# A change to a kernel

A Trainium2 kernel in Tile for eight cores. Each change is traced through the code before it is run; then its result is given, and at the end why.

## The inputs

From the reference program:

~~~python
D_MODEL = 1024
BATCH = 1
SEQ = 2048
DEPTH = 1
HEAD_DIM = 128
DN_HEADS = D_MODEL // 256
DN_WIDTH = DN_HEADS * HEAD_DIM
CONV_WIDTH = 4
CHUNK = 64
SWA_GROUPS = ((128, 1), (512, 4), (2048, 16))
N_GROUPS = 3
SWA_HEADS = D_MODEL // 256
SWA_WIDTH = SWA_HEADS * HEAD_DIM
ROPE_DIM = HEAD_DIM // 4
ROPE_THETA = 500000.0
N_BRANCHES = 2
EPS = 1e-6
NEG_INF = -1e30
IN_SIZES = (3 * DN_WIDTH, DN_WIDTH, DN_HEADS, DN_HEADS,
            N_GROUPS * SWA_WIDTH, N_GROUPS * SWA_WIDTH, N_GROUPS * SWA_WIDTH, SWA_WIDTH,
            N_BRANCHES * D_MODEL)
IN_COLS = sum(IN_SIZES)
kernel_name = "hybrid_gated_deltanet_dilated_swa_block"
_drawn_inputs = setup_float32
def setup_float32(seed: int = 0) -> dict:
    key = jax.random.key(0)
    ks = jax.random.split(key, 13)
    f32 = jnp.float32
    x = jax.random.normal(ks[0], (BATCH, SEQ, D_MODEL), f32)
    norm_w = 1.0 + 0.02 * jax.random.normal(ks[1], (DEPTH, D_MODEL), f32)
    w_in = jax.random.normal(ks[2], (DEPTH, D_MODEL, IN_COLS), f32) * D_MODEL ** -0.5
    conv_w = jax.random.normal(ks[3], (DEPTH, CONV_WIDTH, 1, 3 * DN_WIDTH), f32) * CONV_WIDTH ** -0.5
    dn_a_log = jnp.log(jax.random.uniform(ks[4], (DEPTH, DN_HEADS), f32, 1.0, 16.0))
    dn_dt_bias = 0.1 * jax.random.normal(ks[5], (DEPTH, DN_HEADS), f32)
    dn_norm_w = 1.0 + 0.02 * jax.random.normal(ks[6], (DEPTH, HEAD_DIM), f32)
    q_norm_w = 1.0 + 0.02 * jax.random.normal(ks[7], (DEPTH, N_GROUPS, HEAD_DIM), f32)
    k_norm_w = 1.0 + 0.02 * jax.random.normal(ks[8], (DEPTH, N_GROUPS, HEAD_DIM), f32)
    w_branch_dn = jax.random.normal(ks[9], (DEPTH, DN_WIDTH, D_MODEL), f32) * DN_WIDTH ** -0.5
    w_branch_swa = jax.random.normal(ks[10], (DEPTH, SWA_WIDTH, D_MODEL), f32) * SWA_WIDTH ** -0.5
    w_out = jax.random.normal(ks[11], (DEPTH, D_MODEL, D_MODEL), f32) * D_MODEL ** -0.5
    return {"x": x, "norm_w": norm_w, "w_in": w_in, "conv_w": conv_w, "dn_a_log": dn_a_log,
            "dn_dt_bias": dn_dt_bias, "dn_norm_w": dn_norm_w, "q_norm_w": q_norm_w, "k_norm_w": k_norm_w,
            "w_branch_dn": w_branch_dn, "w_branch_swa": w_branch_swa, "w_out": w_out}
def setup_float32(seed=0):
    import zlib
    import numpy as np
    out = dict(_drawn_inputs(seed))
    spreads = {}
    factors = {'norm_w': 5.165,
     'dn_a_log': 3.44,
     'dn_dt_bias': 8.0,
     'dn_norm_w': 8.0,
     'q_norm_w': 8.0,
     'k_norm_w': 8.0}
    for name, (base, spread) in spreads.items():
        noise = np.random.default_rng([zlib.crc32(name.encode()), seed]).standard_normal(out[name].shape)
        drawn = base * np.exp(spread * noise) if base else spread * noise
        out[name] = __import__('jax').numpy.asarray(drawn.astype(out[name].dtype))
    for name, factor in factors.items():
        out[name] = (out[name] * factor).astype(out[name].dtype)
    return out
def setup_inputs():
    return {k: jnp.asarray(v).astype(jnp.bfloat16) for k, v in setup_float32(0).items()}
~~~

## The kernel

This version passes the check below. Parts that the changes do not touch are left out, as marked.

~~~python
import numpy as np
import ml_dtypes
import concourse.bass as bass
import concourse.tile as tile
from concourse import mybir
BF = mybir.dt.bfloat16
F32 = mybir.dt.float32
ALU = mybir.AluOpType
AF = mybir.ActivationFunctionType
AX = mybir.AxisListType
GROUPS = [list(range(8))]
NEG = -1e30
SCALE = 128.0 ** -0.5
EPS = 1e-6
C_Q, C_K, C_V, C_Z, C_BA = 0, 512, 1024, 1536, 2048
C_SQ, C_SK, C_SV, C_SZ, C_G = 2056, 3592, 5128, 6664, 7176
def input_shard_spec():
    return {}
def _constants():
    bf = ml_dtypes.bfloat16
    p = np.arange(128)[:, None]
    f = np.arange(128)[None, :]
    parts = {}
    parts["ident"] = (p == f).astype(np.float32)
    prev = np.where(f >= p, 0.0, NEG)
    own = np.where(f <= p, 0.0, NEG)
    parts["mask"] = np.concatenate([prev, own], 1)
    parts["ltm"] = np.where(f >= p, 0.0, NEG)
    for s in (1, 2, 4, 8, 16, 32, 64):
        m = -((p // (2 * s) == f // (2 * s)) & ((p // s) % 2 == 1) & ((f // s) % 2 == 0)).astype(np.float32)
        parts["nm%d" % s] = m
        if s == 1:
            parts["nmT1"] = m.T
    sel = np.zeros((128, 8, 128), np.float32)
    for k in range(8):
        sel[k, k, :] = 0.5
    parts["sel"] = sel.reshape(128, 1024)
    offs, o = {}, 0
    for k, v in parts.items():
        offs[k] = (o, v.shape[1])
        o += v.shape[1]
    cb = np.concatenate(list(parts.values()), 1).astype(bf)
    parts32 = {}
    parts32["identf"] = (p == f).astype(np.float32)
    parts32["tri"] = (p <= f).astype(np.float32)
    parts32["ones"] = np.ones((128, 128), np.float32)
    parts32["pair"] = (p // 2 == np.arange(64)[None, :]).astype(np.float32)
    parts32["par"] = (p % 2 == np.arange(2)[None, :]).astype(np.float32)
    parts32["nhalf"] = np.full((128, 16), -0.5, np.float32)
    parts32["half"] = np.full((128, 8), 0.5, np.float32)
    offs32, o = {}, 0
    for k, v in parts32.items():
        offs32[k] = (o, v.shape[1])
        o += v.shape[1]
    cf = np.concatenate(list(parts32.values()), 1).astype(np.float32)
    inv = 500000.0 ** (-np.arange(0, 32, 2, dtype=np.float64) / 32)
    pc = np.zeros((8, 128, 97), np.float32)
    pm = np.zeros((8, 128, 256), np.float32)
    for c in range(8):
        for t in range(3):
            pos = (c * 256 - 128 + t * 128 + np.arange(128)) % 2048
            ang = (pos[:, None].astype(np.float32) * inv[None, :].astype(np.float32)).astype(np.float64)
            pc[c, :, t * 32:t * 32 + 16] = np.cos(ang)
            pc[c, :, t * 32 + 16:t * 32 + 32] = np.sin(ang)
        pc[c, :, 96] = 0.0 if c == 0 else 1.0
        pm[c] = np.concatenate([prev if c > 0 else np.full((128, 128), NEG), own], 1)
    return cb, offs, cf, offs32, pc, pm.astype(bf)
def kernel(tc, ins, outs):
# ... lines 69 to 71 left out
    cb_d = nc.inline_tensor(cb_np, name="tab_bf")
    cf_d = nc.inline_tensor(cf_np, name="tab_f32")
    pc_d = nc.inline_tensor(pc_np, name="tab_core")
    pm_d = nc.inline_tensor(pm_np, name="tab_mask")
    pid = nc.partition_id()
    x_in = ins["x"]
# ... lines 78 to 84 left out
    ):
        def ps(tag, shape=(128, 512), dt=F32, name="ps"):
            return pp.tile(list(shape), dt, tag=tag, name=name, bufs={"pj": 3, "dn": 2, "at": 3}[tag])
        xt = bp.tile([128, 3, 1024], BF, name="xt")
        cb = cp.tile([128, cb_np.shape[1]], BF, name="cb")
        cf = cp.tile([128, cf_np.shape[1]], F32, name="cf")
        pc = cp.tile([128, 97], F32, name="pc")
        pm = cp.tile([128, 256], BF, name="pm")
        rows = cp.tile([63, 128], BF, name="rows")
        nc.sync.dma_start(out=cb[:, 0:128], in_=cb_d[:, 0:128])
        nc.sync.dma_start(out=xt[:, 1:3, :], in_=x_in[0, bass.ds(pid * 256, 256), :].rearrange("(t p) d -> p t d", p=128))
        nc.sync.dma_start(out=xt[:, 0, :], in_=x_in[0, bass.ds(((pid + 7) % 8) * 256 + 128, 128), :])
        nc.scalar.dma_start(out=rows[0:8, :], in_=ins["norm_w"][0].rearrange("(k p) -> k p", p=128))
        nc.scalar.dma_start(out=rows[8:56, :], in_=ins["conv_w"][0, :, 0, :].rearrange("j (c p) -> (j c) p", p=128))
        nc.scalar.dma_start(out=rows[56:57, :], in_=ins["dn_norm_w"][:, :])
        nc.scalar.dma_start(out=rows[57:60, :], in_=ins["q_norm_w"][0])
        nc.scalar.dma_start(out=rows[60:63, :], in_=ins["k_norm_w"][0])
        nc.scalar.dma_start(out=cf[:], in_=cf_d[:, :])
        nc.scalar.dma_start(out=pc[:], in_=pc_d[bass.ds(pid, 1), :, :].rearrange("o p f -> (o p) f"))
        nc.scalar.dma_start(out=cb[:, 128:], in_=cb_d[:, 128:])
        nc.scalar.dma_start(out=pm[:], in_=pm_d[bass.ds(pid, 1), :, :].rearrange("o p f -> (o p) f"))
        w32 = cp.tile([128, 2, 3, 32], BF, name="w32")
        nc.scalar.dma_start(out=w32[:, 0], in_=ins["q_norm_w"][0][:, 0:32].partition_broadcast(128))
        nc.scalar.dma_start(out=w32[:, 1], in_=ins["k_norm_w"][0][:, 0:32].partition_broadcast(128))
        dnp = cp.tile([128, 2, 4], BF, name="dnp")
        nc.scalar.dma_start(out=dnp[:, 0], in_=ins["dn_a_log"][0].partition_broadcast(128))
        nc.scalar.dma_start(out=dnp[:, 1], in_=ins["dn_dt_bias"][0].partition_broadcast(128))
        def CB(k, rows_=128):
            o, n = OB[k]
            return cb[0:rows_, o:o + n]
        def CF(k, rows_=128):
            o, n = OF[k]
            return cf[0:rows_, o:o + n]
        ident = CB("ident")
        def wload(c0, n, eng=None):
            w = wp.tile([128, 8, 512], BF, name="w", tag="w")
            (eng or nc.sync).dma_start(out=w[:, :, 0:n], in_=w_in[:, :, c0:c0 + n])
            return w
        wba = cp.tile([128, 8, 8], BF, name="wba")
        nc.sync.dma_start(out=wba[:], in_=w_in[:, :, C_BA:C_BA + 8])
        def rstd(dst, ss, scale, eps, n):
            tmp = sp.tile([128, n], F32, name="rs_tmp", tag="rs_tmp%d" % n)
            nc.vector.tensor_scalar(out=tmp[:], in0=ss, scalar1=scale, scalar2=eps, op0=ALU.mult, op1=ALU.add)
            nc.gpsimd.tensor_tensor(out=dst, in0=tmp[:], in1=CF("nhalf")[:, 0:n], op=ALU.pow)
        pw_ps = ps("at", (128, 64), BF)
        nc.tensor.transpose(pw_ps[:, 0:63], rows[:], ident[0:63, 0:63])
        pw = cp.tile([128, 63], F32, name="pw")
        nc.vector.tensor_copy(out=pw[:], in_=pw_ps[:, 0:63])
        junk = cp.tile([128, 128], BF, name="junk")
        xsq = bp.tile([128, 3072], BF, name="xsq", tag="gz1")
        xss = cp.tile([128, 3], F32, name="xss")
        xr = cp.tile([128, 3], F32, name="xr")
        for t in (1, 2, 0):
            nc.scalar.activation(out=xsq[:, 0:1024], in_=xt[:, t, :], func=AF.Square, accum_out=xss[:, t:t + 1])
        rstd(xr[:], xss[:], 1.0 / 1024, EPS, 3)
        nc.vector.tensor_tensor(out=xr[:, 0:1], in0=xr[:, 0:1], in1=pc[:, 96:97], op=ALU.mult)
        dx = cp.tile([128, 3, 128], BF, name="dx")
        for t in range(3):
            nc.vector.tensor_scalar(out=dx[:, t, :], in0=ident, scalar1=xr[:, t:t + 1], scalar2=None, op0=ALU.mult)
        hT = bp.tile([128, 8, 384], BF, name="hT", tag="hT")
        for k in range(8):
            hp = ps("at")
            for t in range(3):
                nc.tensor.matmul(hp[:, t * 128:(t + 1) * 128], lhsT=xt[:, t, k * 128:(k + 1) * 128], rhs=dx[:, t, :], start=True, stop=True)
            if k % 2:
                nc.scalar.activation(out=hT[:, k, :], in_=hp[:, 0:384], func=AF.Copy, scale=pw[:, k:k + 1])
            else:
                nc.vector.tensor_scalar(out=hT[:, k, :], in0=hp[:, 0:384], scalar1=pw[:, k:k + 1], scalar2=None, op0=ALU.mult)
        rtab = bp.tile([128, 2, 3, 3, 2, 32], F32, name="rtab", tag="rt")
# ... lines 154 to 164 left out
        weff = cp.tile([128, 3], F32, name="weff")
        nc.vector.tensor_tensor(out=weff[:], in0=pw[:, 57:60], in1=pw[:, 60:63], op=ALU.mult)
        nc.vector.memset(weff[0:32, :], 1.0)
        def own(k, t):
            return hT[:, k, 128 + t * 128:256 + t * 128]
        ba_ps = ps("at", (128, 2, 8))
# ... lines 171 to 174 left out
        ba = sc.tile([128, 2, 8], F32, name="ba")
        nc.vector.tensor_copy(out=ba[:], in_=ba_ps[:])
        th = sc.tile([128, 2, 4], F32, name="th")
        nc.scalar.activation(out=th[:], in_=ba[:, :, 0:4], func=AF.Tanh, scale=0.5)
        beta = sc.tile([128, 8], F32, name="beta")
        nc.vector.tensor_scalar(out=beta[:], in0=th[:].rearrange("p a b -> p (a b)"), scalar1=0.5, scalar2=0.5, op0=ALU.mult, op1=ALU.add)
        sb = sc.tile([128, 8], F32, name="sb")
        nc.gpsimd.tensor_tensor(out=sb[:], in0=beta[:], in1=CF("half"), op=ALU.pow)
        ea = sc.tile([128, 4], F32, name="ea")
        nc.scalar.activation(out=ea[:], in_=dnp[:, 0, :], func=AF.Exp)
        av = sc.tile([128, 2, 4], F32, name="av")
        nc.vector.tensor_tensor(out=av[:], in0=ba[:, :, 4:8], in1=dnp[:, 1:2, :].broadcast_to([128, 2, 4]), op=ALU.add)
        an = sc.tile([128, 2, 4], F32, name="an")
        nc.vector.scalar_tensor_tensor(out=an[:], in0=av[:], scalar=-1.0, in1=av[:], op0=ALU.mult, op1=ALU.min)
        ex = sc.tile([128, 2, 4], F32, name="ex")
        nc.scalar.activation(out=ex[:], in_=an[:], func=AF.Exp)
        ln = sc.tile([128, 2, 4], F32, name="ln")
        nc.scalar.activation(out=ln[:], in_=ex[:], func=AF.Ln, bias=1.0)
        spl = sc.tile([128, 2, 4], F32, name="spl")
        nc.vector.scalar_tensor_tensor(out=spl[:], in0=av[:], scalar=0.0, in1=ln[:], op0=ALU.max, op1=ALU.add)
        g0_ = sc.tile([128, 2, 4], F32, name="g0_")
        nc.vector.tensor_tensor(out=g0_[:], in0=spl[:], in1=ea[:].unsqueeze(1).broadcast_to([128, 2, 4]), op=ALU.mult)
        gg = sc.tile([128, 2, 4], F32, name="gg")
        nc.vector.tensor_scalar(out=gg[:], in0=g0_[:], scalar1=-1.0, scalar2=-110.0, op0=ALU.mult, op1=ALU.max)
        with tc.sbuf_pool(name="dnw", bufs=2) as dp:
            diag = dp.tile([128, 48, 128], BF, name="diag", bufs=1)
            for j in range(48):
                nc.gpsimd.tensor_scalar(out=diag[:, j, :], in0=ident, scalar1=pw[:, 8 + j:9 + j], scalar2=0.0, op0=ALU.mult, op1=ALU.add)
            rawT = dp.tile([128, 12, 259], BF, name="rawT", bufs=1)
# ... lines 204 to 214 left out
            for t in range(2):
                hs = slice(t * 4, t * 4 + 4)
                tg = dp.tile([128, 4, 128], F32, name="tg", tag="f5", bufs=2)
# ... lines 218 to 221 left out
                gcp = ps("at", (128, 4))
                nc.tensor.matmul(gcp[:], lhsT=CF("tri"), rhs=gg[:, t, :], start=True, stop=True)
                gc = dp.tile([128, 4], F32, name="gc", tag="gc")
                nc.vector.tensor_copy(out=gc[:], in_=gcp[:])
                ngc = dp.tile([128, 4], F32, name="ngc", tag="ngc")
                nc.vector.tensor_scalar(out=ngc[:], in0=gc[:], scalar1=-1.0, scalar2=None, op0=ALU.mult)
                dg = dp.tile([128, 4], F32, name="dg", tag="dg")
                nc.vector.tensor_tensor(out=dg[:], in0=gr[:, :, 127], in1=gc[:], op=ALU.subtract)
                egc = dp.tile([128, 4], F32, name="egc", tag="egc")
                edg = dp.tile([128, 4], F32, name="edg", tag="edg")
                egl = bp.tile([128, 4], F32, name="egl%d" % t)
# ... lines 233 to 235 left out
                egr = dp.tile([128, 4, 128], BF, name="egr", tag="egr")
                nc.scalar.activation(out=egr[:], in_=gr[:], func=AF.Exp)
                dta = dp.tile([128, 4, 128], F32, name="dta", tag="f5", bufs=2)
                nc.vector.tensor_tensor(out=dta[:], in0=gr[:], in1=CB("ltm").unsqueeze(1).broadcast_to([128, 4, 128]), op=ALU.add)
                DT = dp.tile([128, 4, 128], BF, name="DT", tag="DT")
# ... lines 241 to 243 left out
                for s in range(3):
# ... lines 245 to 249 left out
                    tt = dp.tile([128, 512], F32, name="tt", tag="f5", bufs=2)
                    nc.scalar.activation(out=tt[:], in_=cps[:], func=AF.Tanh, scale=0.5)
                    y = dp.tile([128, 4, 128], BF, name="y", tag="y%d" % s, bufs=1)
                    nc.vector.scalar_tensor_tensor(out=y[:].rearrange("p a b -> p (a b)"), in0=tt[:], scalar=1.0, in1=cps[:], op0=ALU.add, op1=ALU.mult)
                    y2.append(y)
                ss = dp.tile([128, 2, 4], F32, name="ssd", tag="ssd")
                for s in range(2):
                    sq = dp.tile([128, 4, 128], BF, name="sq", tag="b5")
                    nc.vector.tensor_tensor(out=sq[:], in0=y2[s][:], in1=y2[s][:], op=ALU.mult)
                    nc.vector.tensor_reduce(out=ss[:, s, :], in_=sq[:], axis=AX.X, op=ALU.add)
                rr = dp.tile([128, 8], F32, name="rr", tag="rr")
                rstd(rr[:], ss[:].rearrange("p a b -> p (a b)"), 1.0, 4 * EPS, 8)
                rk = dp.tile([128, 4], F32, name="rk", tag="rk")
                nc.vector.tensor_tensor(out=rk[:], in0=rr[:, 4:8], in1=sb[:, hs], op=ALU.mult)
                qh = dp.tile([128, 4, 128], BF, name="qh", tag="qh", bufs=1)
                kt = dp.tile([128, 4, 128], BF, name="kt", tag="kt", bufs=1)
                vk = dp.tile([128, 4, 2, 128], BF, name="vk", tag="vk", bufs=1)
                kd = bp.tile([128, 4, 128], BF, name="kd%d" % t)
# ... lines 268 to 277 left out
                kqT = dp.tile([128, 4, 2, 128], BF, name="kqT", tag="kqT", bufs=1)
                nc.scalar.activation(out=kqT[:], in_=tp[:], func=AF.Copy)
                qgT = bp.tile([128, 4, 128], BF, name="qgT%d" % t)
                nc.vector.tensor_tensor(out=qgT[:], in0=kqT[:, :, 1, :], in1=egr[:], op=ALU.mult)
                LT = dp.tile([128, 4, 128], BF, name="LT", tag="LT", bufs=2)
                AT = bp.tile([128, 4, 128], BF, name="AT%d" % t)
# ... lines 284 to 293 left out
                L = dp.tile([128, 4, 128], BF, name="L", tag="L")
                nc.scalar.activation(out=L[:], in_=lp[:], func=AF.Copy)
                def bc(k):
                    return CB(k).unsqueeze(1).broadcast_to([128, 4, 128])
                nL = {}
                def make_nl(s):
                    nL[s] = dp.tile([128, 4, 128], BF, name="nL", tag="nL", bufs=2)
                    nc.gpsimd.tensor_tensor(out=nL[s][:], in0=L[:], in1=bc("nm%d" % s), op=ALU.mult)
                T = dp.tile([128, 4, 128], BF, name="T", tag="T%d" % t, bufs=2)
                TT = dp.tile([128, 4, 128], BF, name="TT", tag="TT%d" % t, bufs=2)
                t0 = dp.tile([128, 4, 128], BF, name="t0", tag="b5")
                nc.vector.tensor_tensor(out=t0[:], in0=L[:], in1=bc("nm1"), op=ALU.mult)
                nc.vector.tensor_tensor(out=T[:], in0=t0[:], in1=bc("ident"), op=ALU.add)
                t1 = dp.tile([128, 4, 128], BF, name="t1", tag="b5")
                nc.vector.tensor_tensor(out=t1[:], in0=LT[:], in1=bc("nmT1"), op=ALU.mult)
                nc.vector.tensor_tensor(out=TT[:], in0=t1[:], in1=bc("ident"), op=ALU.add)
                for s in (2, 4, 8, 16, 32, 64):
# ... lines 311 to 314 left out
                    Z = dp.tile([128, 4, 128], BF, name="Z", tag="Z", bufs=2)
# ... lines 316 to 319 left out
                    TTn = dp.tile([128, 4, 128], BF, name="TT", tag="TT%d" % t, bufs=2)
                    nc.vector.tensor_tensor(out=TTn[:], in0=tp1[:], in1=TT[:], op=ALU.add)
                    if s != 64:
# ... lines 323 to 325 left out
                        Tn = dp.tile([128, 4, 128], BF, name="T", tag="T%d" % t, bufs=2)
                        nc.vector.tensor_tensor(out=Tn[:], in0=tp2[:], in1=T[:], op=ALU.add)
                        T = Tn
                    TT = TTn
                uw = bp.tile([128, 4, 2, 128], BF, name="uw%d" % t)
# ... lines 331 to 339 left out
                wT = bp.tile([128, 4, 128], BF, name="wT%d" % t)
                nc.vector.tensor_copy(out=wT[:], in_=wtp[:])
                st_dn.append(dict(uw=uw, wT=wT, kd=kd, qgT=qgT, AT=AT, egl=egl))
            send = bp.tile([128, 2, 4, 128], BF, name="send")
            d0, d1 = st_dn
            B1 = dp.tile([128, 4, 128], BF, name="B1", tag="TT0", bufs=2)
            M1 = dp.tile([128, 4, 128], BF, name="M1", tag="T0", bufs=2)
            M2T = dp.tile([128, 4, 128], BF, name="M2T", tag="T1", bufs=2)
            B2 = dp.tile([128, 4, 128], BF, name="B2", tag="TT1", bufs=2)
# ... lines 349 to 374 left out
        gath = bp.tile([128, 8, 1024], BF, name="gath", tag="g16")
        with tc.collective(replica_groups=GROUPS, shared_outs=[gath[:]], sems=1) as cc:
            (recv,) = cc.sems
            inc = cc.remote_dma_broadcast_einops(gath[:], send[:].rearrange("p a h d -> p (a h d)"), remote_sem=recv, repeat="R p f -> S p R f")
            cc.wait_inc(recv, inc, acquire=[gath[:]])
        a2a_in = {1: bp.tile([128, 8, 384], BF, name="a2a_in1", tag="gz1"), 2: bp.tile([128, 8, 384], BF, name="a2a_in2", tag="gz2")}
        ao = bp.tile([128, 2, 8, 384], BF, name="ao", tag="ao")
        a2a_out = {1: ao[:, 0], 2: ao[:, 1]}
        qT0 = bp.tile([128, 4, 256], BF, name="qT0")
        kT0 = bp.tile([128, 4, 384], BF, name="kT0")
        v0 = bp.tile([128, 3, 512], BF, name="v0")
        def qk_tile(g, t, wq, wk):
            qks = (0, 1) if t else (1,)
            raw = sp.tile([128, 2, 512], F32, name="raw", tag="raw")
            ssq = sp.tile([128, 2, 4], F32, name="ssq", tag="ssq")
            for qk in qks:
                pj = ps("pj")
                for k in range(8):
                    nc.tensor.matmul(pj[:], lhsT=hT[:, k, t * 128:(t + 1) * 128], rhs=(wq, wk)[qk][:, k, :], start=(k == 0), stop=(k == 7))
                nc.scalar.activation(out=raw[:, qk, :], in_=pj[:], func=AF.Copy)
                for h in range(4):
                    nc.scalar.activation(out=junk[:], in_=raw[:, qk, h * 128:(h + 1) * 128], func=AF.Square, accum_out=ssq[:, qk, h:h + 1])
            rq = sp.tile([128, 2, 4], F32, name="rq", tag="rq")
            q0 = qks[0]
            n = 4 * len(qks)
            rstd(rq[:, q0:2, :].rearrange("p a b -> p (a b)"), ssq[:, q0:2, :].rearrange("p a b -> p (a b)"), 1.0 / 128, EPS, n)
            xn = sp.tile([128, 2, 4, 128], BF, name="xn", tag="xn")
            for qk in qks:
                for h in range(4):
                    nc.vector.tensor_scalar(out=xn[:, qk, h, :], in0=raw[:, qk, h * 128:(h + 1) * 128], scalar1=rq[:, qk, h:h + 1], scalar2=None, op0=ALU.mult)
            ra = sp.tile([128, 2, 4, 32], F32, name="ra", tag="ra", bufs=1)
            rb = sp.tile([128, 2, 4, 32], F32, name="rb", tag="rb", bufs=1)
            n2 = len(qks)
            sl = slice(q0, 2)
            def tb(tab, a, b):
                return tab[:, t, g, sl, a:b].unsqueeze(2).broadcast_to([128, n2, 4, b - a])
            nc.gpsimd.tensor_tensor(out=ra[:, sl], in0=xn[:, sl, :, 0:32], in1=tb(ctab, 0, 32), op=ALU.mult)
            nc.gpsimd.tensor_tensor(out=rb[:, sl, :, 0:16], in0=xn[:, sl, :, 16:32], in1=tb(stab, 0, 16), op=ALU.mult)
            nc.gpsimd.tensor_tensor(out=rb[:, sl, :, 16:32], in0=xn[:, sl, :, 0:16], in1=tb(stab, 16, 32), op=ALU.mult)
            nc.gpsimd.tensor_tensor(out=xn[:, sl, :, 0:32], in0=ra[:, sl], in1=rb[:, sl], op=ALU.add)
            tp = ps("at", (128, 2, 4, 128), BF)
            for qk in qks:
                for h in range(4):
                    nc.tensor.transpose(tp[:, qk, h, :], xn[:, qk, h, :], ident)
            return tp
        for g in (2, 1):
# ... lines 421 to 439 left out
            with tc.collective(replica_groups=GROUPS, shared_outs=[a2a_out[g]], sems=1) as cc:
                (recv,) = cc.sems
                inc = cc.remote_dma_broadcast_einops(a2a_out[g], a2a_in[g][:], remote_sem=recv, rearrange="R P S F -> S P R F")
                cc.wait_inc(recv, inc, acquire=[a2a_out[g]])
        wq = wload(C_SQ, 512)
        wk = wload(C_SK, 512)
# ... lines 446 to 455 left out
        with tc.sbuf_pool(name="late1", bufs=1, reuse_waits="tile") as lp1, tc.sbuf_pool(name="late", bufs=2, reuse_waits="tile") as lp:
            def attend(tiles, mst, lst):
                n = len(tiles)
                sm = lp.tile([128, 4, 256], F32, name="sm", tag="sm")
                mx = lp.tile([128, 4], F32, name="mx", tag="mx")
                for i, (q, kk, nk, mask, vs) in enumerate(tiles):
                    if i % 2 == 0:
                        s_ps = ps("at", (128, 2, 256))
# ... lines 464 to 467 left out
                nm = lp.tile([128, 4], F32, name="nm", tag="nm")
                nc.vector.tensor_scalar(out=nm[:, 0:n], in0=mx[:, 0:n], scalar1=-SCALE, scalar2=None, op0=ALU.mult)
                P = lp.tile([128, 4, 256], BF, name="P", tag="P")
                for i, (q, kk, nk, mask, vs) in enumerate(tiles):
                    nc.scalar.activation(out=P[:, i, 0:nk], in_=sm[:, i, 0:nk], func=AF.Exp, scale=SCALE, bias=nm[:, i:i + 1], accum_out=lst[:, i:i + 1])
                rl = lp.tile([128, 4], F32, name="rl", tag="rl")
# ... lines 474 to 476 left out
                PT = lp.tile([128, 4, 2, 128], BF, name="PT", tag="PT")
                pt_ps = ps("at", (128, 4, 2, 128), BF)
                full = all(t[2] == 256 for t in tiles)
                for i, (q, kk, nk, mask, vs) in enumerate(tiles):
                    for c in range(nk // 128):
                        nc.tensor.transpose(pt_ps[:, i, c, :], P[:, i, c * 128:(c + 1) * 128], ident)
# ... lines 483 to 489 left out
                o_ps = ps("at", (128, 4, 128))
# ... lines 491 to 494 left out
            O0T = bp.tile([128, 4, 256], BF, name="O0T")
            st0 = bp.tile([128, 2, 2, 4], F32, name="st0")
# ... lines 497 to 504 left out
            gz2 = bp.tile([128, 3072], BF, name="gz2", tag="gz2")
            gz1 = bp.tile([128, 3072], BF, name="gz1", tag="gz1")
            szT = gz2[:, 1024:3072].rearrange("p (a b c) -> p a b c", a=2, b=4)
            gTa, gTb = gz1[:].rearrange("p (a b c) -> p a b c", b=2, c=256), gz2[:, 0:1024].rearrange("p (a b c) -> p a b c", b=2, c=256)
            for zi, c0 in enumerate((C_Z, C_SZ)):
                w = wload(c0, 512)
                for hh in range(2):
# ... lines 512 to 516 left out
                    zt = sp.tile([128, 2, 256], F32, name="zt", tag="raw")
                    nc.scalar.activation(out=zt[:], in_=pj[:], func=AF.Tanh, scale=0.5)
                    nc.vector.scalar_tensor_tensor(out=szT[:, zi, hh * 2:hh * 2 + 2, :], in0=zt[:], scalar=1.0, in1=pj[:], op0=ALU.add, op1=ALU.mult)
            for gi in range(4):
                w = wload(C_G + gi * 512, 512)
                br, base = gi // 2, (gi % 2) * 4
                for hh in range(2):
# ... lines 524 to 528 left out
                    zt = sp.tile([128, 2, 256], F32, name="zt", tag="raw")
# ... lines 530 to 532 left out
            back_in = lp1.tile([128, 8, 256], BF, name="back_in")
            back_out = lp1.tile([128, 8, 256], BF, name="back_out")
            st1 = bp.tile([128, 4, 2, 2], F32, name="st1")
            st2 = bp.tile([128, 2, 8], F32, name="st2")
            V, Qc = {}, {}
            for g in (2, 1):
                nb, nj = (8, 16) if g == 2 else (2, 64)
                Qc[g] = lp1.tile([128, 1024], BF, name="Qc%d" % g)
                vc = lp.tile([128, 1024], BF, name="vc", tag="vc", bufs=1)
# ... lines 542 to 544 left out
                vps = ps("at", (128, 8, 128), BF)
                V[g] = lp1.tile([128, 8, 128], BF, name="V%d" % g)
                for u in range(8):
                    nc.tensor.transpose(vps[:, u, :], vc[:, u * 128:(u + 1) * 128], ident)
# ... lines 549 to 572 left out
            s1p = ps("at", (4, 4, 128))
            for n in range(4):
                nc.tensor.transpose(s1p[:, n, :], st1[:, n, :, :].rearrange("q a b -> q (a b)"), CF("identf"))
            s2p = ps("at", (16, 128))
            nc.tensor.transpose(s2p[:], st2[:].rearrange("q a b -> q (a b)"), CF("identf"))
            s1r = bp.tile([4, 512], F32, name="s1r")
            s2r = bp.tile([16, 128], F32, name="s2r")
            nc.vector.tensor_copy(out=s1r[:], in_=s1p[:].rearrange("k n q -> k (n q)"))
            nc.vector.tensor_copy(out=s2r[:], in_=s2p[:])
            r1 = bp.tile([8, 4, 64], F32, name="r1")
            r2 = bp.tile([8, 16, 16], F32, name="r2")
            with tc.collective(replica_groups=GROUPS, shared_outs=[back_out[:], r1[:], r2[:]], sems=1) as cc:
# ... lines 585 to 587 left out
                inc += cc.remote_dma_broadcast_einops(back_out[:], back_in[:], remote_sem=recv, rearrange="R P S F -> S P R F")
                cc.wait_inc(recv, inc, acquire=[back_out[:], r1[:], r2[:]])
            nc.vector.memset(gath[:, 7, 512:1024], 0.0)
            for c in range(1, 7):
# ... lines 592 to 595 left out
            S = lp.tile([128, 4, 128], BF, name="S", tag="S")
            nc.vector.tensor_copy(out=S[:].rearrange("p a b -> p (a b)"), in_=gath[:].rearrange("p c f -> p (c f)")[:, bass.ds(((pid + 7) % 8) * 1024 + 512, 512)])
            whalf = cp.tile([128, 1], F32, name="whalf")
            nc.vector.tensor_scalar(out=whalf[:], in0=pw[:, 56:57], scalar1=0.5, scalar2=None, op0=ALU.mult)
            odnT = bp.tile([128, 4, 256], BF, name="odnT")
            for t in range(2):
# ... lines 602 to 605 left out
                vn = lp.tile([128, 4, 128], BF, name="vn", tag="vn")
# ... lines 607 to 611 left out
                if t == 0:
# ... lines 613 to 615 left out
                    Sn = lp.tile([128, 4, 128], BF, name="S", tag="S")
                    for h in range(4):
                        nc.vector.scalar_tensor_tensor(out=Sn[:, h, :], in0=S[:, h, :], scalar=d["egl"][:, h:h + 1], in1=s2[:, h, :], op0=ALU.mult, op1=ALU.add)
                    S = Sn
                osb = sp.tile([128, 4, 128], F32, name="osb", tag="raw")
                nc.scalar.activation(out=osb[:], in_=op[:], func=AF.Copy)
                oss = lp.tile([128, 4], F32, name="oss", tag="oss")
                for h in range(4):
                    nc.scalar.activation(out=junk[:], in_=osb[:, h, :], func=AF.Square, accum_out=oss[:, h:h + 1])
                orr = lp.tile([128, 4], F32, name="orr", tag="orr")
                rstd(orr[:], oss[:], 1.0 / 128, EPS, 4)
                on = lp.tile([128, 4, 128], BF, name="on", tag="on")
# ... lines 628 to 633 left out
            l0 = lp.tile([128, 2, 2, 8], F32, name="l0", tag="l0", bufs=1)
# ... lines 635 to 637 left out
            m0p = ps("at", (8, 2, 128))
# ... lines 639 to 641 left out
            stt = bp.tile([8, 2, 3, 128], F32, name="stt")
# ... lines 643 to 648 left out
            mm = lp.tile([8, 128], F32, name="mm", tag="mm", bufs=1)
            nc.vector.tensor_tensor(out=mm[:], in0=stt[:, 0, 0, :], in1=stt[:, 0, 1, :], op=ALU.max)
            nc.vector.tensor_tensor(out=mm[:], in0=mm[:], in1=stt[:, 0, 2, :], op=ALU.max)
            df = lp.tile([8, 3, 128], F32, name="df", tag="df", bufs=1)
            nc.vector.tensor_tensor(out=df[:], in0=stt[:, 0], in1=mm[:].unsqueeze(1).broadcast_to([8, 3, 128]), op=ALU.subtract)
            ee = lp.tile([8, 3, 128], F32, name="ee", tag="ee", bufs=1)
# ... lines 655 to 659 left out
            al = lp.tile([8, 3, 128], BF, name="al", tag="al", bufs=1)
            nc.vector.tensor_tensor(out=al[:], in0=ee[:], in1=mm[:].unsqueeze(1).broadcast_to([8, 3, 128]), op=ALU.mult)
            osw = bp.tile([128, 4, 256], BF, name="osw")
            for hp in range(8):
                h, p = hp // 2, hp % 2
                ap_ = ps("at", (128, 3, 128))
                nc.tensor.matmul(ap_[:].rearrange("d g i -> d (g i)"), lhsT=CB("sel", 8)[:, hp * 128:(hp + 1) * 128], rhs=al[:].rearrange("z g i -> z (g i)"), start=True, stop=True)
                ma = lp.tile([128, 3, 128], BF, name="ma", tag="ma")
                nc.vector.tensor_tensor(out=ma[:, 0], in0=ap_[:, 0], in1=O0T[:, h, p:256:2], op=ALU.mult)
                nc.vector.tensor_tensor(out=ma[:, 1:3], in0=ap_[:, 1:3], in1=back_out[:, hp, :].rearrange("d (g i) -> d g i", g=2), op=ALU.mult)
                mb = lp.tile([128, 128], BF, name="mb", tag="mb")
# ... lines 671 to 673 left out
            wbd = wp.tile([128, 4, 1024], BF, name="wbd", tag="w")
            nc.sync.dma_start(out=wbd[:], in_=ins["w_branch_dn"][0].rearrange("(k p) c -> p k c", p=128))
            wbs = wp.tile([128, 4, 1024], BF, name="wbs", tag="w")
            nc.sync.dma_start(out=wbs[:], in_=ins["w_branch_swa"][0].rearrange("(k p) c -> p k c", p=128))
            wo = []
            for half in range(2):
                w = wp.tile([128, 8, 512], BF, name="wo", tag="w")
                nc.sync.dma_start(out=w[:], in_=ins["w_out"][0].rearrange("(k p) c -> p k c", p=128)[:, :, half * 512:(half + 1) * 512])
                wo.append(w)
            mT = bp.tile([128, 8, 256], BF, name="mT", tag="hT")
            for c in range(8):
# ... lines 685 to 688 left out
                yg = lp.tile([128, 2, 256], BF, name="yg", tag="yg")
                nc.vector.tensor_tensor(out=yg[:], in0=yp[:], in1=gTa[:, c] if c < 6 else gTb[:, c - 6], op=ALU.mult)
                nc.vector.tensor_tensor(out=mT[:, c, :], in0=yg[:, 0], in1=yg[:, 1], op=ALU.add)
            fin = bp.tile([128, 2, 1024], BF, name="fin", tag="rt")
            ov = out[0].rearrange("(r t p) f -> p r t f", p=128, t=2)
            for t in range(2):
                fing = bp.tile([128, 8, 1024], BF, name="fing", tag="g16") if t else bp.tile([128, 8, 1024], BF, name="fing0", tag="ao")
# ... lines 696 to 700 left out
                with tc.collective(replica_groups=GROUPS, shared_outs=[fing[:]], sems=1) as cc:
                    (recv,) = cc.sems
                    inc = cc.remote_dma_broadcast_einops(fing[:], fin[:, t, :], remote_sem=recv, repeat="R p f -> S p R f")
                    cc.wait_inc(recv, inc, acquire=[fing[:]])
                for r in range(8):
                    (nc.sync if r % 2 else nc.scalar).dma_start(out=ov[:, r, t], in_=fing[:, r])
~~~

## The check

Each version is built for the chip and then run in the instruction-level simulator with its race detector on. The run must end, and the outputs must be finite and agree with the reference within bounds. A version can fail by a data race, a semaphore race, a deadlock, NaN or inf, wrong values, a read of memory that it has not written, or a refusal by the build. The simulator fills memory that was never written with NaN and refuses most reads of bytes that still belong to an earlier tile. Tile gives a tile its slot at its first write; tiles of one tag take their slots in the order in which the code first writes them, while other ready work may be reordered; a deadlock over slots is found when the kernel is built. The race detector takes semaphore waits and drains, with what follows from them, as order. Queue order serves between TensorE's matmuls and transposes, except in the row-tile case below; on another engine it does not order a compute instruction's write after an earlier compute instruction's read, whatever the distance. It also counts as data races, when nothing orders them, two engines on one PSUM bank and 32-partition quadrant, reads included; two matmuls from different row tiles of one tiling mode into one bank and quadrant; and two Pool instructions in which different Q7 cores both read or both write the same 16 partitions, the cores being counted from each operand's start partition. A wait on an engine's compute instruction covers its earlier compute instructions. Most reads of SBUF or PSUM bytes last written under another tensor's name are refused, padding included.

## Change 1, to the kernel above

~~~diff
--- before.py
+++ after.py
@@ -3,8 +3,12 @@
 import concourse.bass as bass
 import concourse.tile as tile
 from concourse import mybir
+from concourse.bass import Dst, RemoteDMATransfer
+from concourse.libnrt import PhysicalAddress, get_dma_mask_from_physical
+from concourse.libnrt import logical_to_physical_core_id
 BF = mybir.dt.bfloat16
 F32 = mybir.dt.float32
+F16 = mybir.dt.float16
 ALU = mybir.AluOpType
 AF = mybir.ActivationFunctionType
 AX = mybir.AxisListType
@@ -71,6 +75,7 @@
     cb_np, OB, cf_np, OF, pc_np, pm_np = _constants()
     cb_d = nc.inline_tensor(cb_np, name="tab_bf")
     cf_d = nc.inline_tensor(cf_np, name="tab_f32")
+    idh_d = nc.inline_tensor(np.eye(128, dtype=np.float16), name="tab_f16")
     pc_d = nc.inline_tensor(pc_np, name="tab_core")
     pm_d = nc.inline_tensor(pm_np, name="tab_mask")
     pid = nc.partition_id()
@@ -91,24 +96,29 @@
         pc = cp.tile([128, 97], F32, name="pc")
         pm = cp.tile([128, 256], BF, name="pm")
         rows = cp.tile([63, 128], BF, name="rows")
-        nc.sync.dma_start(out=cb[:, 0:128], in_=cb_d[:, 0:128])
-        nc.sync.dma_start(out=xt[:, 1:3, :], in_=x_in[0, bass.ds(pid * 256, 256), :].rearrange("(t p) d -> p t d", p=128))
+        idh = cp.tile([128, 128], F16, name="idh")
+        w32 = cp.tile([128, 2, 3, 32], BF, name="w32")
+        dnp = cp.tile([128, 2, 4], BF, name="dnp")
+        xown = x_in[0, bass.ds(pid * 256, 256), :].rearrange("(t p) d -> p t d", p=128)
+        nc.sync.dma_start(out=xt[:, 1, :], in_=xown[:, 0])
+        nc.scalar.dma_start(out=xt[:, 2, :], in_=xown[:, 1])
         nc.sync.dma_start(out=xt[:, 0, :], in_=x_in[0, bass.ds(((pid + 7) % 8) * 256 + 128, 128), :])
-        nc.scalar.dma_start(out=rows[0:8, :], in_=ins["norm_w"][0].rearrange("(k p) -> k p", p=128))
-        nc.scalar.dma_start(out=rows[8:56, :], in_=ins["conv_w"][0, :, 0, :].rearrange("j (c p) -> (j c) p", p=128))
-        nc.scalar.dma_start(out=rows[56:57, :], in_=ins["dn_norm_w"][:, :])
-        nc.scalar.dma_start(out=rows[57:60, :], in_=ins["q_norm_w"][0])
-        nc.scalar.dma_start(out=rows[60:63, :], in_=ins["k_norm_w"][0])
-        nc.scalar.dma_start(out=cf[:], in_=cf_d[:, :])
-        nc.scalar.dma_start(out=pc[:], in_=pc_d[bass.ds(pid, 1), :, :].rearrange("o p f -> (o p) f"))
-        nc.scalar.dma_start(out=cb[:, 128:], in_=cb_d[:, 128:])
-        nc.scalar.dma_start(out=pm[:], in_=pm_d[bass.ds(pid, 1), :, :].rearrange("o p f -> (o p) f"))
-        w32 = cp.tile([128, 2, 3, 32], BF, name="w32")
-        nc.scalar.dma_start(out=w32[:, 0], in_=ins["q_norm_w"][0][:, 0:32].partition_broadcast(128))
-        nc.scalar.dma_start(out=w32[:, 1], in_=ins["k_norm_w"][0][:, 0:32].partition_broadcast(128))
-        dnp = cp.tile([128, 2, 4], BF, name="dnp")
-        nc.scalar.dma_start(out=dnp[:, 0], in_=ins["dn_a_log"][0].partition_broadcast(128))
-        nc.scalar.dma_start(out=dnp[:, 1], in_=ins["dn_dt_bias"][0].partition_broadcast(128))
+        nc.gpsimd.dma_start(out=cf[:], in_=cf_d[:, :])
+        nc.gpsimd.dma_start(out=idh[:], in_=idh_d[:, :])
+        nc.gpsimd.dma_start(out=cb[:, 0:128], in_=cb_d[:, 0:128])
+        nc.gpsimd.dma_start(out=rows[0:8, :], in_=ins["norm_w"][0].rearrange("(k p) -> k p", p=128))
+        nc.gpsimd.dma_start(out=rows[8:56, :], in_=ins["conv_w"][0, :, 0, :].rearrange("j (c p) -> (j c) p", p=128))
+        nc.gpsimd.dma_start(out=rows[56:57, :], in_=ins["dn_norm_w"][:, :])
+        nc.gpsimd.dma_start(out=rows[57:60, :], in_=ins["q_norm_w"][0])
+        nc.gpsimd.dma_start(out=rows[60:63, :], in_=ins["k_norm_w"][0])
+        nc.gpsimd.dma_start(out=pc[:], in_=pc_d[bass.ds(pid, 1), :, :].rearrange("o p f -> (o p) f"))
+        def late_params():
+            nc.gpsimd.dma_start(out=cb[:, 128:], in_=cb_d[:, 128:])
+            nc.gpsimd.dma_start(out=dnp[:, 0], in_=ins["dn_a_log"][0].partition_broadcast(128))
+            nc.gpsimd.dma_start(out=dnp[:, 1], in_=ins["dn_dt_bias"][0].partition_broadcast(128))
+            nc.gpsimd.dma_start(out=w32[:, 0], in_=ins["q_norm_w"][0][:, 0:32].partition_broadcast(128))
+            nc.gpsimd.dma_start(out=w32[:, 1], in_=ins["k_norm_w"][0][:, 0:32].partition_broadcast(128))
+            nc.gpsimd.dma_start(out=pm[:], in_=pm_d[bass.ds(pid, 1), :, :].rearrange("o p f -> (o p) f"))
         def CB(k, rows_=128):
             o, n = OB[k]
             return cb[0:rows_, o:o + n]
@@ -131,25 +141,29 @@
         pw = cp.tile([128, 63], F32, name="pw")
         nc.vector.tensor_copy(out=pw[:], in_=pw_ps[:, 0:63])
         junk = cp.tile([128, 128], BF, name="junk")
-        xsq = bp.tile([128, 3072], BF, name="xsq", tag="gz1")
+        xsq = bp.tile([128, 3072], BF, name="xsq", tag="ao")
+        xh = bp.tile([128, 3, 1024], F16, name="xh", tag="gz1")
         xss = cp.tile([128, 3], F32, name="xss")
         xr = cp.tile([128, 3], F32, name="xr")
         for t in (1, 2, 0):
-            nc.scalar.activation(out=xsq[:, 0:1024], in_=xt[:, t, :], func=AF.Square, accum_out=xss[:, t:t + 1])
-        rstd(xr[:], xss[:], 1.0 / 1024, EPS, 3)
-        nc.vector.tensor_tensor(out=xr[:, 0:1], in0=xr[:, 0:1], in1=pc[:, 96:97], op=ALU.mult)
-        dx = cp.tile([128, 3, 128], BF, name="dx")
-        for t in range(3):
-            nc.vector.tensor_scalar(out=dx[:, t, :], in0=ident, scalar1=xr[:, t:t + 1], scalar2=None, op0=ALU.mult)
-        hT = bp.tile([128, 8, 384], BF, name="hT", tag="hT")
-        for k in range(8):
-            hp = ps("at")
-            for t in range(3):
-                nc.tensor.matmul(hp[:, t * 128:(t + 1) * 128], lhsT=xt[:, t, k * 128:(k + 1) * 128], rhs=dx[:, t, :], start=True, stop=True)
-            if k % 2:
-                nc.scalar.activation(out=hT[:, k, :], in_=hp[:, 0:384], func=AF.Copy, scale=pw[:, k:k + 1])
+            if t == 2:
+                nc.vector.scalar_tensor_tensor(out=xsq[:, t * 1024:(t + 1) * 1024], in0=xt[:, t, :], scalar=1.0, in1=xt[:, t, :], op0=ALU.mult, op1=ALU.mult, accum_out=xss[:, t:t + 1])
             else:
-                nc.vector.tensor_scalar(out=hT[:, k, :], in0=hp[:, 0:384], scalar1=pw[:, k:k + 1], scalar2=None, op0=ALU.mult)
+                nc.scalar.activation(out=xsq[:, t * 1024:(t + 1) * 1024], in_=xt[:, t, :], func=AF.Square, accum_out=xss[:, t:t + 1])
+            rstd(xr[:, t:t + 1], xss[:, t:t + 1], 1.0 / 1024, EPS, 1)
+            if t == 0:
+                nc.vector.tensor_tensor(out=xr[:, 0:1], in0=xr[:, 0:1], in1=pc[:, 96:97], op=ALU.mult)
+            nc.vector.tensor_scalar(out=xh[:, t, :], in0=xt[:, t, :], scalar1=xr[:, t:t + 1], scalar2=None, op0=ALU.mult)
+        late_params()
+        hT = bp.tile([128, 8, 384], F16, name="hT", tag="hT")
+        for k2 in range(4):
+            hp = ps("at", (128, 2, 384), F16)
+            for t in (1, 2, 0):
+                for i in range(2):
+                    nc.tensor.transpose(hp[:, i, t * 128:(t + 1) * 128], xh[:, t, (2 * k2 + i) * 128:(2 * k2 + i + 1) * 128], idh[:])
+            k = 2 * k2
+            nc.scalar.activation(out=hT[:, k, :], in_=hp[:, 0, :], func=AF.Copy, scale=pw[:, k:k + 1])
+            nc.vector.tensor_scalar(out=hT[:, k + 1, :], in0=hp[:, 1, :], scalar1=pw[:, k + 1:k + 2], scalar2=None, op0=ALU.mult)
         rtab = bp.tile([128, 2, 3, 3, 2, 32], F32, name="rtab", tag="rt")
         ctab, stab = rtab[:, 0], rtab[:, 1]
         for t in range(3):
@@ -199,7 +213,7 @@
         with tc.sbuf_pool(name="dnw", bufs=2) as dp:
             diag = dp.tile([128, 48, 128], BF, name="diag", bufs=1)
             for j in range(48):
-                nc.gpsimd.tensor_scalar(out=diag[:, j, :], in0=ident, scalar1=pw[:, 8 + j:9 + j], scalar2=0.0, op0=ALU.mult, op1=ALU.add)
+                (nc.gpsimd if j % 4 == 3 else nc.vector).tensor_scalar(out=diag[:, j, :], in0=ident, scalar1=pw[:, 8 + j:9 + j], scalar2=0.0, op0=ALU.mult, op1=ALU.add)
             rawT = dp.tile([128, 12, 259], BF, name="rawT", bufs=1)
             for s in range(3):
                 w = wload(s * 512, 512)
@@ -373,16 +387,16 @@
                 nc.tensor.matmul(bcp[:, h, :], lhsT=M2T[:, h, :], rhs=B1[:, h, :], start=True, stop=True)
             nc.vector.tensor_tensor(out=send[:, 1], in0=bcp[:], in1=B2[:], op=ALU.add)
         gath = bp.tile([128, 8, 1024], BF, name="gath", tag="g16")
-        with tc.collective(replica_groups=GROUPS, shared_outs=[gath[:]], sems=1) as cc:
+        with tc.collective(replica_groups=GROUPS, stream="s0", shared_outs=[gath[:]], sems=1) as cc:
             (recv,) = cc.sems
             inc = cc.remote_dma_broadcast_einops(gath[:], send[:].rearrange("p a h d -> p (a h d)"), remote_sem=recv, repeat="R p f -> S p R f")
             cc.wait_inc(recv, inc, acquire=[gath[:]])
-        a2a_in = {1: bp.tile([128, 8, 384], BF, name="a2a_in1", tag="gz1"), 2: bp.tile([128, 8, 384], BF, name="a2a_in2", tag="gz2")}
-        ao = bp.tile([128, 2, 8, 384], BF, name="ao", tag="ao")
+        a2a_in = {1: bp.tile([128, 8, 384], F16, name="a2a_in1", tag="gz1"), 2: bp.tile([128, 8, 384], F16, name="a2a_in2", tag="gz2")}
+        ao = bp.tile([128, 2, 8, 384], F16, name="ao", tag="ao")
         a2a_out = {1: ao[:, 0], 2: ao[:, 1]}
-        qT0 = bp.tile([128, 4, 256], BF, name="qT0")
-        kT0 = bp.tile([128, 4, 384], BF, name="kT0")
-        v0 = bp.tile([128, 3, 512], BF, name="v0")
+        qT0 = bp.tile([128, 4, 256], F16, name="qT0")
+        kT0 = bp.tile([128, 4, 384], F16, name="kT0")
+        v0 = bp.tile([128, 3, 512], F16, name="v0")
         def qk_tile(g, t, wq, wk):
             qks = (0, 1) if t else (1,)
             raw = sp.tile([128, 2, 512], F32, name="raw", tag="raw")
@@ -398,7 +412,7 @@
             q0 = qks[0]
             n = 4 * len(qks)
             rstd(rq[:, q0:2, :].rearrange("p a b -> p (a b)"), ssq[:, q0:2, :].rearrange("p a b -> p (a b)"), 1.0 / 128, EPS, n)
-            xn = sp.tile([128, 2, 4, 128], BF, name="xn", tag="xn")
+            xn = sp.tile([128, 2, 4, 128], F16, name="xn", tag="xn")
             for qk in qks:
                 for h in range(4):
                     nc.vector.tensor_scalar(out=xn[:, qk, h, :], in0=raw[:, qk, h * 128:(h + 1) * 128], scalar1=rq[:, qk, h:h + 1], scalar2=None, op0=ALU.mult)
@@ -412,10 +426,10 @@
             nc.gpsimd.tensor_tensor(out=rb[:, sl, :, 0:16], in0=xn[:, sl, :, 16:32], in1=tb(stab, 0, 16), op=ALU.mult)
             nc.gpsimd.tensor_tensor(out=rb[:, sl, :, 16:32], in0=xn[:, sl, :, 0:16], in1=tb(stab, 16, 32), op=ALU.mult)
             nc.gpsimd.tensor_tensor(out=xn[:, sl, :, 0:32], in0=ra[:, sl], in1=rb[:, sl], op=ALU.add)
-            tp = ps("at", (128, 2, 4, 128), BF)
+            tp = ps("at", (128, 2, 4, 128), F16)
             for qk in qks:
                 for h in range(4):
-                    nc.tensor.transpose(tp[:, qk, h, :], xn[:, qk, h, :], ident)
+                    nc.tensor.transpose(tp[:, qk, h, :], xn[:, qk, h, :], idh[:])
             return tp
         for g in (2, 1):
             wq = wload(C_SQ + g * 512, 512)
@@ -437,7 +451,7 @@
                     for k in range(8):
                         nc.tensor.matmul(pj[:, h2, :], lhsT=wv[:, k, h * 128:(h + 1) * 128], rhs=hT[:, k, 128:384], start=(k == 0), stop=(k == 7))
                 nc.vector.tensor_copy(out=buf[:, 2, hh * 2:hh * 2 + 2], in_=pj[:].rearrange("d h (i p) -> d h p i", p=2))
-            with tc.collective(replica_groups=GROUPS, shared_outs=[a2a_out[g]], sems=1) as cc:
+            with tc.collective(replica_groups=GROUPS, stream="s1", shared_outs=[a2a_out[g]], sems=1) as cc:
                 (recv,) = cc.sems
                 inc = cc.remote_dma_broadcast_einops(a2a_out[g], a2a_in[g][:], remote_sem=recv, rearrange="R P S F -> S P R F")
                 cc.wait_inc(recv, inc, acquire=[a2a_out[g]])
@@ -467,19 +481,19 @@
                 nc.vector.tensor_scalar(out=mst, in0=mx[:, 0:n], scalar1=SCALE, scalar2=None, op0=ALU.mult)
                 nm = lp.tile([128, 4], F32, name="nm", tag="nm")
                 nc.vector.tensor_scalar(out=nm[:, 0:n], in0=mx[:, 0:n], scalar1=-SCALE, scalar2=None, op0=ALU.mult)
-                P = lp.tile([128, 4, 256], BF, name="P", tag="P")
+                P = lp.tile([128, 4, 256], F16, name="P", tag="P")
                 for i, (q, kk, nk, mask, vs) in enumerate(tiles):
                     nc.scalar.activation(out=P[:, i, 0:nk], in_=sm[:, i, 0:nk], func=AF.Exp, scale=SCALE, bias=nm[:, i:i + 1], accum_out=lst[:, i:i + 1])
                 rl = lp.tile([128, 4], F32, name="rl", tag="rl")
                 nc.vector.reciprocal(out=rl[:, 0:n], in_=lst)
                 for i, (q, kk, nk, mask, vs) in enumerate(tiles):
                     nc.vector.tensor_scalar(out=P[:, i, 0:nk], in0=P[:, i, 0:nk], scalar1=rl[:, i:i + 1], scalar2=None, op0=ALU.mult)
-                PT = lp.tile([128, 4, 2, 128], BF, name="PT", tag="PT")
-                pt_ps = ps("at", (128, 4, 2, 128), BF)
+                PT = lp.tile([128, 4, 2, 128], F16, name="PT", tag="PT")
+                pt_ps = ps("at", (128, 4, 2, 128), F16)
                 full = all(t[2] == 256 for t in tiles)
                 for i, (q, kk, nk, mask, vs) in enumerate(tiles):
                     for c in range(nk // 128):
-                        nc.tensor.transpose(pt_ps[:, i, c, :], P[:, i, c * 128:(c + 1) * 128], ident)
+                        nc.tensor.transpose(pt_ps[:, i, c, :], P[:, i, c * 128:(c + 1) * 128], idh[:])
                 if full:
                     nc.scalar.activation(out=PT[:, 0:n // 2], in_=pt_ps[:, 0:n // 2], func=AF.Copy)
                     nc.vector.tensor_copy(out=PT[:, n // 2:n], in_=pt_ps[:, n // 2:n])
@@ -492,7 +506,7 @@
                     for c, v in enumerate(vs):
                         nc.tensor.matmul(o_ps[:, i, :], lhsT=v, rhs=PT[:, i, c, :], start=(c == 0), stop=(c == len(vs) - 1))
                 return o_ps
-            O0T = bp.tile([128, 4, 256], BF, name="O0T")
+            O0T = bp.tile([128, 4, 256], F16, name="O0T")
             st0 = bp.tile([128, 2, 2, 4], F32, name="st0")
             for blk in range(2):
                 tiles = []
@@ -530,22 +544,22 @@
                     nc.scalar.activation(out=zt[:], in_=pj[:], func=AF.Tanh, scale=0.5)
                     c0_ = base + hh * 2
                     nc.gpsimd.tensor_scalar(out=gTa[:, c0_:c0_ + 2, br, :] if c0_ < 6 else gTb[:, 0:2, br, :], in0=zt[:], scalar1=0.5, scalar2=0.5, op0=ALU.mult, op1=ALU.add)
-            back_in = lp1.tile([128, 8, 256], BF, name="back_in")
-            back_out = lp1.tile([128, 8, 256], BF, name="back_out")
+            back_in = lp1.tile([128, 8, 256], F16, name="back_in")
+            back_out = lp1.tile([128, 8, 256], F16, name="back_out")
             st1 = bp.tile([128, 4, 2, 2], F32, name="st1")
             st2 = bp.tile([128, 2, 8], F32, name="st2")
             V, Qc = {}, {}
             for g in (2, 1):
                 nb, nj = (8, 16) if g == 2 else (2, 64)
-                Qc[g] = lp1.tile([128, 1024], BF, name="Qc%d" % g)
-                vc = lp.tile([128, 1024], BF, name="vc", tag="vc", bufs=1)
+                Qc[g] = lp1.tile([128, 1024], F16, name="Qc%d" % g)
+                vc = lp.tile([128, 1024], F16, name="vc", tag="vc", bufs=1)
                 for eng, dst, off in ((nc.vector, Qc[g], 0), (nc.gpsimd, vc, 256)):
                     eng.tensor_copy(out=dst[:].rearrange("d (u r j) -> d u r j", u=nb, r=8),
                                     in_=a2a_out[g][:, :, off:off + 128].rearrange("d r (j u) -> d u r j", u=nb))
-                vps = ps("at", (128, 8, 128), BF)
-                V[g] = lp1.tile([128, 8, 128], BF, name="V%d" % g)
+                vps = ps("at", (128, 8, 128), F16)
+                V[g] = lp1.tile([128, 8, 128], F16, name="V%d" % g)
                 for u in range(8):
-                    nc.tensor.transpose(vps[:, u, :], vc[:, u * 128:(u + 1) * 128], ident)
+                    nc.tensor.transpose(vps[:, u, :], vc[:, u * 128:(u + 1) * 128], idh[:])
                 nc.scalar.activation(out=V[g][:, 0:4], in_=vps[:, 0:4], func=AF.Copy)
                 nc.vector.tensor_copy(out=V[g][:, 4:8], in_=vps[:, 4:8])
             own_mask = CB("mask")[:, 128:256]
@@ -581,7 +595,7 @@
             nc.vector.tensor_copy(out=s2r[:], in_=s2p[:])
             r1 = bp.tile([8, 4, 64], F32, name="r1")
             r2 = bp.tile([8, 16, 16], F32, name="r2")
-            with tc.collective(replica_groups=GROUPS, shared_outs=[back_out[:], r1[:], r2[:]], sems=1) as cc:
+            with tc.collective(replica_groups=GROUPS, stream="s2", shared_outs=[back_out[:], r1[:], r2[:]], sems=1) as cc:
                 (recv,) = cc.sems
                 inc = cc.remote_dma_broadcast_einops(r1[:], s1r[:], remote_sem=recv, rearrange="Z k (S m) -> S Z k m")
                 inc += cc.remote_dma_broadcast_einops(r2[:], s2r[:], remote_sem=recv, rearrange="Z k (S m) -> S Z k m")
@@ -698,9 +712,18 @@
                     for k in range(8):
                         nc.tensor.matmul(op[:], lhsT=mT[:, k, t * 128:(t + 1) * 128], rhs=wo[half][:, k, :], start=(k == 0), stop=(k == 7))
                     nc.vector.tensor_tensor(out=fin[:, t, half * 512:(half + 1) * 512], in0=op[:], in1=xt[:, 1 + t, half * 512:(half + 1) * 512], op=ALU.add)
-                with tc.collective(replica_groups=GROUPS, shared_outs=[fing[:]], sems=1) as cc:
+                with tc.collective(replica_groups=GROUPS, stream="fin%d" % t, shared_outs=[fing[:]], sems=1) as cc:
                     (recv,) = cc.sems
-                    inc = cc.remote_dma_broadcast_einops(fing[:], fin[:, t, :], remote_sem=recv, repeat="R p f -> S p R f")
-                    cc.wait_inc(recv, inc, acquire=[fing[:]])
+                    for arm in tc.SwitchCoreId([mybir.EngineType.Pool], n=128):
+                        me = arm.logical % 8
+                        here = logical_to_physical_core_id(arm.logical, 0, trn_type="TRN2")
+                        root = logical_to_physical_core_id(arm.logical - me, 0, trn_type="TRN2")
+                        to = PhysicalAddress.from_phys(root)
+                        engines = [e for e in range(16) if get_dma_mask_from_physical(here, root) >> e & 1][:8]
+                        cc.remote_dma_fused([RemoteDMATransfer(
+                            dma_engine_mask=sum(1 << e for e in engines), srcs=[fin[:, t, :]],
+                            dsts=[Dst(fing[:, me, :], rid=to.rid, pnc=to.pnc, write_sem=recv.sem)])])
+                        if me == 0:
+                            cc.wait_inc(recv, 64, acquire=[fing[:]])
                 for r in range(8):
                     (nc.sync if r % 2 else nc.scalar).dma_start(out=ov[:, r, t], in_=fing[:, r])
~~~

### Trace

Step 1. Hunks in order.
- Imports `Dst`, `RemoteDMATransfer` and core-id helpers; adds `F16`.
- `idh_d`: a 128x128 fp16 identity in DRAM.
- Loads: `idh`, `w32`, `dnp` allocated early; `xt` loaded by three DMAs; constants moved to the gpsimd queue; `late_params()` defers `cb[:, 128:]`, `dnp`, `w32`, `pm`.
- Norm: `xsq` goes to tag "ao", `xh` (fp16) takes "gz1", one rstd per t, `dx` goes; `hT` becomes fp16, filled from transposes through an fp16 PSUM tile.
- `diag`: three of four builds move to VectorE.
- `gath` collective: stream "s0". `a2a_in`, `ao`, `qT0`, `kT0`, `v0`, `xn`, `tp`: fp16.
- a2a collectives: stream "s1".
- `P`, `PT`, `pt_ps`, `O0T`, `back_in`, `back_out`, `Qc`, `vc`, `vps`, `V`: fp16; back collective: stream "s2".
- Final collective: stream "fin0"/"fin1"; the broadcast is replaced by one send to a root inside `SwitchCoreId`; the wait is only for `me == 0`, with the value 64.

Step 2. Is every moved load written before its first read? `transpose(pw_ps[:, 0:63], rows[:], ident[0:63, 0:63])` reads `rows` and `cb[:, 0:128]`; all five row DMAs (0:8, 8:56, 56:57, 57:60, 60:63) and the ident load precede it. `rstd` reads `CF("nhalf")`, loaded by the first gpsimd DMA. `pc[:, 96:97]` is loaded before the t = 0 trip. `late_params()` is called before the rotary table, the gates and the masks. Each name has its writer ahead of its printed readers, and Tile supplies the waits.

Step 3. Norm loop, order 1, 2, 0. Trip t = 1: ScalarE squares into `xsq[:, 1024:2048]`, sum into `xss[:, 1:2]`, then `xr[:, 1:2]`, then `xh[:, 1, :]`. Trip t = 2: VectorE multiplies `xt` by itself with an fp32 `accum_out`; both tensor inputs start at partition 0, so no quadrant mismatch arises. Trip t = 0: `xr[:, 0:1]` is multiplied by the core flag before `xh[:, 0, :]` uses it. The three columns are separate and all are written.

Step 4. Do the reused tags fit? `xsq` is 3072 x 2 = 6144 B in "ao", whose tile `ao` is 2 x 8 x 384 x 2 = 12288 B. `xh` is 3 x 1024 x 2 = 6144 B in "gz1", equal to `a2a_in1`. First writes run `xsq`, `ao`, `fing0` in one tag, and `xh`, `a2a_in1`, `gz1` in the other. No earlier tile is read after its successor in the printed lines. The changed fp16 tiles have the size of their bf16 forms; `idh` adds 256 B while `dx` gave back 768 B.

Step 5. PSUM in the new transposes. `hp` is 2 x 384 x 2 = 1536 B, inside a 2 KiB bank. The first trip k2 = 0 takes columns 0-255 of `xh`, and the last, k2 = 3, columns 768-1023. Each transpose writes 128 unit-step fp16 elements starting at a multiple of 256 B, so every pair is an aligned word as the Trainium skill's PSUM page asks of 2-byte transposes. It clears bank bits without clearing data, and nothing accumulates there. ScalarE and VectorE both read `hp`, from one bank; Tile serializes same-bank pairs of two engines.

Step 6. Is fp16 a value risk? `hT` is normalised x times a weight near 5.2, so tens at most. Normalised q and k lie below sqrt(128) in magnitude, and the effective norm product near 64 keeps them under about 1000, far below 65504. `P` lies in 0..1. Matmuls now mix fp16 `hT` with bf16 weights; the Trainium skill does not say that two 16-bit formats may not meet, and no printed check decides it.

Step 7. `diag` on VectorE: j = 0, 1, 2 go to VectorE, 3 to Pool, 47 to Pool. Slices are disjoint and `pw` is fp32; the operands are legal. Does another removed block carry a wait? Outside the final collective, only `dx` and its matmuls go, and their readers go with them.

Step 8. Final collective: who writes `fing` on each core? The only write is `dsts=[Dst(fing[:, me, :], rid=to.rid, pnc=to.pnc, write_sem=recv.sem)]`, with `root = logical_to_physical_core_id(arm.logical - me, ...)`. Logical core 0: me = 0, root 0, slot 0. Core 3: me = 3, root = core 0, slot 3. Core 7: root = core 0, slot 7. So core 0 receives slots 0..7. Cores 1 to 7 receive nothing, where the old `repeat="R p f -> S p R f"` gave every core all eight slots.

Step 9. The count at the root: eight senders, eight engines each, `wait_inc(recv, 64, ...)`. One increment per participating engine gives 8 x 8 = 64, which is consistent; how the fused call counts is not printed, so no fault is drawn from it.

Step 10. Are the reads of `fing` restricted to the root too? `for r in range(8): (nc.sync if r % 2 else nc.scalar).dma_start(out=ov[:, r, t], in_=fing[:, r])` sits outside the arms and outside the collective, with no condition. Core 3 runs it at t = 0 for r = 0: it reads `fing0`, a tile in tag "ao" whose bytes were last written as `ao`, the a2a result. At t = 1, `fing` is in "g16", whose bytes were last written as `gath`. No local instruction writes `fing` on any core; declaring it in `shared_outs` moves no data.

Step 11. Could a line make those bytes valid on cores 1..7? The `me == 0` guard covers only the wait; the `acquire` likewise runs only there. Nothing fills `fing` locally, not even a core's own slot. The read therefore meets bytes of an earlier tensor's name, which the check refuses.

Step 12. Weighing. The read of `fing` on seven cores is certain on any schedule and comes first at t = 0 with `fing0`. Wrong output on those cores would only follow if the read were allowed. The remaining doubts, the 64 count and fp16 with bf16, rest on unprinted behaviour. A plausible escape is that only core 0 is judged, but the read itself is refused during the run. The forecast is a read of bytes that still hold another tile's data.

Verdict before the run: it reads memory that it has not written, or goes out of bounds (chance of passing: 17 in 100).

### Result

The version read memory that it had not written, or went out of bounds.

~~~text
concourse.bass_interp.WorkerFailure: Worker process crashed during simulation: 2 (exit code 1), 3 (exit code 1), 4 (exit code 1), 5 (exit code 1), 6 (exit code 1), 7 (exit code 1), 8 (exit code 1)
Worker 2 raised RuntimeError: Attempt to read data for sbuf tensor fing0_2632 (id: 372) accessed memory that's potentially conflicting with
- ao_1136 (line 395, id: 173)
(The other workers' errors are in this exception's `raised`, and on stderr.)
~~~

## Trying a fix

Steps 8, 10 and 11 found it: workers 2 to 8 are logical cores 1 to 7, and worker 2's refused `fing0_2632` sits on `ao_1136` in tag "ao". Every core reads `fing`, so every core must receive all eight slots; the root-only send is replaced, everything else kept.

~~~diff
--- before.py
+++ after.py
@@ -715,15 +715,6 @@
                 with tc.collective(replica_groups=GROUPS, stream="fin%d" % t, shared_outs=[fing[:]], sems=1) as cc:
                     (recv,) = cc.sems
-                    for arm in tc.SwitchCoreId([mybir.EngineType.Pool], n=128):
-                        me = arm.logical % 8
-                        here = logical_to_physical_core_id(arm.logical, 0, trn_type="TRN2")
-                        root = logical_to_physical_core_id(arm.logical - me, 0, trn_type="TRN2")
-                        to = PhysicalAddress.from_phys(root)
-                        engines = [e for e in range(16) if get_dma_mask_from_physical(here, root) >> e & 1][:8]
-                        cc.remote_dma_fused([RemoteDMATransfer(
-                            dma_engine_mask=sum(1 << e for e in engines), srcs=[fin[:, t, :]],
-                            dsts=[Dst(fing[:, me, :], rid=to.rid, pnc=to.pnc, write_sem=recv.sem)])])
-                        if me == 0:
-                            cc.wait_inc(recv, 64, acquire=[fing[:]])
+                    inc = cc.remote_dma_broadcast_einops(fing[:], fin[:, t, :], remote_sem=recv, repeat="R p f -> S p R f")
+                    cc.wait_inc(recv, inc, acquire=[fing[:]])
                 for r in range(8):
                     (nc.sync if r % 2 else nc.scalar).dma_start(out=ov[:, r, t], in_=fing[:, r])
~~~

Each core now receives slots 0 to 7 of `fing` in both trips and acquires the whole tile, so its reads meet data of that tile's name. The count comes from the call and no longer from 64. Tile sizes do not change. What remains is the streams "fin0" and "fin1" under a broadcast, a hidden fault at t = 1, and the fp16 values, which the run has not compared yet; none looks likely to fail. Chance of passing: 84 in 100.

The patched version passed the check.

The run confirms that a full `fing` on every core lifts the refusal, and that the rest of the change passes as it stands; it was not run on a chip. The patch cures the fault, since the reads now meet received data, but gives up the send to one root. "every core must receive all eight slots" says too much: confining the reads of `fing` to the root would also avoid the refused reads.

## Why change 1 failed

The rule is the check's: most reads of SBUF or PSUM bytes last written under another tensor's name are refused, and these DMAs' reads of `fing` are among them. Before the change, `repeat="R p f -> S p R f"` filled `fing` on each core that reads it. `cc.wait_inc`, as called here, executes nothing and fills nothing, so it could not help.

On a chip (not run) the read would not fault: seven cores would store stale data in `out`. Whether that spoils the result depends on whether `out` is shared between cores and on which cores are judged, which the printed lines do not show.

The trace in hindsight. Right, and by the right cause. Steps 8 and 10 decided it. Step 10 says too much in "No local instruction writes `fing` on any core": the root's own send fills slot 0 of its own `fing`, as step 8 has it; for cores 1 to 7 the sentence holds. Its "last written as `ao`" is right for the slot r = 0 that it names, but `ao` has 12288 B and `fing0` 16384 B, so it covers only slots 0 to 5. Step 11's "runs only there" is loose: the wait is only declared in the root's arm, and a read after the join waits for the largest count over the arms, to which the join pads the others. That wait fills no bytes, so the conclusion stands. The patched version keeps the fp16 `hT` beside the bf16 weights, so that doubt of step 6 closes for the check. It drops the value 64, so the doubt of step 9 stays open. Step 6's bound leans on left-out lines for how `weff` is applied. The patched version writes `out` on every core and so leaves open which cores are judged.

To carry over. When a broadcast to all cores becomes a send to one root, check every later read of the destination: either it is confined to the core that receives, or each core that reads must still get the bytes it reads, sent by a peer or written locally. A wait or a `shared_outs` entry fills no bytes.
